# A change to a kernel

A Trainium2 kernel in Tile. Each change is traced through the code before it is run; then its result is given, and at the end why.

## The inputs

From the reference program:

~~~python
D_MODEL = 1024
BATCH = 1
SEQ = 256
DEPTH = 1
EPS = 1e-6
CONV_WIDTH = 4
N_BRANCHES = 3
GMLP_WIDTH = D_MODEL
GMLP_GROUPS = 8
GMLP_GROUP_DIM = GMLP_WIDTH // GMLP_GROUPS
GMLP_CHUNK = 128
LRU_WIDTH = D_MODEL
LRU_HEADS = 8
LRU_HEAD_DIM = LRU_WIDTH // LRU_HEADS
LRU_C = 8.0
SSD_WIDTH = D_MODEL
SSD_HEAD_DIM = 64
SSD_HEADS = SSD_WIDTH // SSD_HEAD_DIM
SSD_GROUPS = 4
SSD_HEADS_PER_GROUP = SSD_HEADS // SSD_GROUPS
SSD_STATE = 128
SSD_CHUNK = 128
SSD_CONV_DIM = SSD_WIDTH + 2 * SSD_GROUPS * SSD_STATE
MLP_HIDDEN = 4 * D_MODEL
GMLP_IN = 2 * GMLP_WIDTH
LRU_IN = 2 * LRU_WIDTH
SSD_IN = SSD_WIDTH + SSD_CONV_DIM + SSD_HEADS
GATE_IN = N_BRANCHES * D_MODEL
D_IN = GMLP_IN + LRU_IN + SSD_IN + GATE_IN
SPLIT_POINTS = (GMLP_IN,
                GMLP_IN + LRU_IN,
                GMLP_IN + LRU_IN + SSD_WIDTH,
                GMLP_IN + LRU_IN + SSD_WIDTH + SSD_CONV_DIM,
                GMLP_IN + LRU_IN + SSD_IN)
HEAD_DIM = 64
ATT_HEADS = 8
D_FF = 2816
def setup_inputs(seed=0):
    out = dict(first_inputs(seed))
    for name, value in second_inputs(seed + 1).items():
        if name != "x":
            out[name + "_2"] = value
    return out
def setup_inputs(seed=0):
    import zlib
    import numpy as np
    out = dict(_drawn_inputs(seed))
    spreads = {}
    factors = {'lru_b_r': 8.0,
     'lru_b_i': 6.653,
     'rwkv_w2_2': 2.798,
     'rwkv_k_k_2': 2.768,
     'rwkv_lnx_w_2': 3.679,
     'rwkv_lnx_b_2': 22.2,
     'ffn2_post_g_2': 3.543,
     'attn_out_g_2': 2.824,
     'rwkv_r_k_2': 2.892}
    for name, (base, spread) in spreads.items():
        noise = np.random.default_rng([zlib.crc32(name.encode()), seed]).standard_normal(out[name].shape)
        drawn = base * np.exp(spread * noise) if base else spread * noise
        out[name] = __import__('jax').numpy.asarray(drawn.astype(out[name].dtype))
    for name, factor in factors.items():
        out[name] = (out[name] * factor).astype(out[name].dtype)
    return out
~~~

## The kernel

This version passes the check below. Parts that the changes do not touch are left out, as marked.

~~~python
import numpy as np
from contextlib import ExitStack
import concourse.bass as bass
import concourse.tile as tile
from concourse import mybir
from concourse.masks import make_identity
from concourse._compat import with_exitstack
F = mybir.dt.float32
R = mybir.dt.float32r
I32 = mybir.dt.int32
AF = mybir.ActivationFunctionType
OP = mybir.AluOpType
P = 128
S = 256
D = 1024
class Core:
    def __init__(self, ctx, tc, slots=26, wraw=2, wsp=5):
        self.tc = tc
        self.nc = nc = tc.nc
        pool = lambda name, bufs: ctx.enter_context(tc.tile_pool(name=name, bufs=bufs))
        self.wrawp = pool("wraw", wraw)
        self.wspp = pool("wsp", wsp)
        self.cp = pool("cp", 1)
        self.bp = pool("bp", slots)
        self.sp = pool("sp", 1)
        self.dp = ctx.enter_context(tc.tile_pool(name="dp", bufs=1, space=bass.MemoryType.DRAM))
        self.ps = ctx.enter_context(tc.tile_pool(name="ps", bufs=8, space=bass.MemoryType.PSUM))
        self.n = 0
        self.ident = self.const([P, P], "ident")
# ... lines 30 to 32 left out
    def const(self, shape, name, dtype=F):
        return self.cp.tile(shape, dtype, name=name)
    def psum(self, name="b"):
        self.n += 1
        return self.ps.tile([P, 512], F, tag="b", name=f"{name}_{self.n}")
    def m4(self, shape, name, dtype=F):
        self.n += 1
        return self.bp.tile(shape, dtype, tag="m4", name=f"{name}_{self.n}")
    def m2(self, shape, name, dtype=F):
        self.n += 1
        return self.sp.tile(shape, dtype, tag="m2", name=f"{name}_{self.n}", bufs=8)
    def m1(self, shape, name, dtype=F):
        self.n += 1
        return self.sp.tile(shape, dtype, tag="m1", name=f"{name}_{self.n}", bufs=8)
    def sm(self, shape, name, dtype=F):
        self.n += 1
        return self.sp.tile(shape, dtype, tag="sm", name=f"{name}_{self.n}", bufs=16)
    def sT(self, shape, name, dtype=F):
        self.n += 1
        return self.sp.tile(shape, dtype, tag="sT", name=f"{name}_{self.n}", bufs=6)
    def fpair(self, name, dtype=F):
        return [self.m4([P, 4, S], f"{name}{i}", dtype) for i in range(2)]
    def fhl(self, name):
        return self.fpair(name + "h", R), self.fpair(name + "l", R)
    def wstream(self, w, r0, kt, c0, ncol):
        nc = self.nc
        self.n += 1
        raw = self.wrawp.tile([P, kt, ncol], F, tag="raw", name=f"raw_{self.n}")
        nc.sync.dma_start(raw, w[r0:r0 + kt * P, c0:c0 + ncol].rearrange("(k p) n -> p k n", p=P))
        out = []
        for j in range(kt * ncol // 1024):
            src = raw[:, :, j * P:(j + 1) * P] if kt == 8 else raw[:, j * kt // 2:(j + 1) * kt // 2]
            shp = [P, 8, P] if kt == 8 else [P, kt // 2, ncol]
            hi = self.wspp.tile(shp, R, tag="whi", name=f"whi_{self.n}_{j}")
            lo = self.wspp.tile(shp, R, tag="wlo", name=f"wlo_{self.n}_{j}")
# ... lines 68 to 71 left out
    def mm_f(self, out, w, x, m=P):
        nc = self.nc
        wh, wl = w
        xh, xl = x
        for k in range(8):
            a = wh[:, k, :m]
            bh, bl = xh[k // 4][:, k % 4, :], xl[k // 4][:, k % 4, :]
            nc.tensor.matmul(out, a, bh, start=k == 0, stop=False)
            nc.tensor.matmul(out, a, bl, start=False, stop=False)
            nc.tensor.matmul(out, wl[:, k, :m], bh, start=False, stop=k == 7)
    def mm_t(self, out, ah, al, w, k, c0, n, start, stop):
        nc = self.nc
        wh, wl = w
        nc.tensor.matmul(out, ah, wh[:, k, c0:c0 + n], start=start, stop=False)
        nc.tensor.matmul(out, ah, wl[:, k, c0:c0 + n], start=False, stop=False)
        nc.tensor.matmul(out, al, wh[:, k, c0:c0 + n], start=False, stop=stop)
    def split(self, hi, lo, src, eng=None):
        nc = self.nc
        nc.scalar.activation(hi, src, AF.Copy)
        (eng or nc.vector).tensor_tensor(lo, src, hi.bitcast(F), op=OP.subtract)
    def bcast(self, vec, n=D):
        g = self.m4([P, n], "gain")
        self.nc.gpsimd.dma_start(g, bass.AP(tensor=vec.tensor, offset=vec.offset, ap=[[0, P], [1, n]]))
        return g
    def proj_f(self, w, c0, x, then, width=256):
        units = self.wstream(w, 0, 8, c0, width)
        ps = self.psum("pf")
        for j in range(width // P):
            self.mm_f(ps[:, j * S:(j + 1) * S], units[j], x)
        then(ps)
    def proj_t(self, w, c0, x, then):
        xh, xl = x
        ps = [self.psum("pt") for _ in range(2)]
        for i in range(2):
            units = self.wstream(w, i * 512, 4, c0, 512)
            for tok in range(2):
                ts = slice(tok * P, (tok + 1) * P)
                for k in range(4):
                    self.mm_t(ps[tok], xh[i][:, k, ts], xl[i][:, k, ts], units[k // 2], k % 2, 0, 512,
                              i == 0 and k == 0, i == 1 and k == 3)
        for tok in range(2):
            then(ps[tok], tok)
    def junk(self, n):
        self.n += 1
        return self.sp.tile([P, n], mybir.dt.bfloat16, tag="junk", name=f"junk_{self.n}", bufs=1)
    def rstd_of(self, ss, n, eps, cols=1):
        nc = self.nc
        r = self.sm([P, cols], "rstd")
        nc.vector.tensor_scalar(r, ss, 1.0 / n, eps, op0=OP.mult, op1=OP.add)
        nc.gpsimd.tensor_tensor(r, r, self.neghalf[:, :cols], op=OP.pow)
        return r
    def sumsq(self, src, n=D):
        ss = self.sm([P, 1], "ss")
        self.nc.scalar.activation(self.junk(n), src, AF.Square, accum_out=ss)
        return ss
    def transposed(self, src, x, tok):
        nc = self.nc
        for q in range(2):
            tp = self.psum("tp")
            for i in range(4):
                nc.tensor.transpose(tp[:, i * P:(i + 1) * P], src[:, (q * 4 + i) * P:(q * 4 + i + 1) * P], self.ident)
            ts = slice(tok * P, (tok + 1) * P)
            self.split(x[0][q][:, :, ts], x[1][q][:, :, ts], tp.rearrange("p (k t) -> p k t", t=P))
    def norm_f(self, h, gain):
        x = self.fhl("x")
        for tok in range(2):
            r = self.rstd_of(self.sumsq(h[tok]), D, 1e-6)
            xn = self.m4([P, D], "xn")
            self.nc.vector.scalar_tensor_tensor(xn, h[tok], r, gain, op0=OP.mult, op1=OP.mult)
            self.transposed(xn, x, tok)
        return x
    def ffn_loop(self, n, up, wd):
        acc = [[self.psum("acc") for _ in range(2)] for _ in range(2)]
        prev = None
        def down(s, ah, al, d):
            for tok in range(2):
                ts = slice(tok * P, (tok + 1) * P)
                for c in range(2):
                    for k in range(2):
                        self.mm_t(acc[tok][c], ah[:, k, ts], al[:, k, ts], d[k], 0, c * 512, 512,
                                  s == 0 and k == 0, s == n - 1 and k == 1)
# ... lines 153 to 163 left out
    def ffn2nd(self, h, pre, wg, wu, wd, post, ff=2816):
# ... lines 165 to 167 left out
        gpost = self.bcast(post)
        def up(s):
            g = self.wstream(wg, 0, 8, s * 256, 256)
            u = self.wstream(wu, 0, 8, s * 256, 256)
# ... lines 172 to 184 left out
    def post_residual(self, h, acc, gpost, factor):
        nc = self.nc
        s2 = self.sm([P, 2], "ss2")
        for c in range(2):
            nc.scalar.activation(self.junk(512), acc[c], AF.Square, accum_out=s2[:, c:c + 1])
        ss = self.sm([P, 1], "ss")
        nc.vector.tensor_tensor(ss, s2[:, 0:1], s2[:, 1:2], op=OP.add)
        r = self.rstd_of(ss, D, 1e-6)
        f = self.m4([P, D], "xn")
        for c in range(2):
            cs = slice(c * 512, (c + 1) * 512)
            nc.vector.scalar_tensor_tensor(f[:, cs], acc[c], r, gpost[:, cs], op0=OP.mult, op1=OP.mult)
            if factor == 1.0:
                nc.vector.tensor_tensor(h[:, cs], h[:, cs], f[:, cs], op=OP.add)
            else:
                nc.vector.scalar_tensor_tensor(h[:, cs], f[:, cs], factor, h[:, cs], op0=OP.mult, op1=OP.add)
class Block1:
# ... lines 202 to 209 left out
        at = 0
# ... lines 211 to 241 left out
    def conv(self, ps, dst, fb, wcol, bcol, nb):
        nc = self.nc
        pr = self.par
        tap = lambda k: pr[:, wcol + k * nb + fb:wcol + k * nb + fb + 1]
        nc.scalar.activation(dst, ps, AF.Identity, scale=tap(3), bias=pr[:, bcol + fb:bcol + fb + 1])
        for k in (2, 1, 0):
            d = 3 - k
            nc.vector.scalar_tensor_tensor(dst[:, d:], ps[:, :S - d], tap(k), dst[:, d:], op0=OP.mult, op1=OP.add)
    def block1(self, h, a):
# ... lines 251 to 268 left out
            def out_then(ps, tok):
                hv = h[tok][:, n * 512:(n + 1) * 512]
                nc.vector.tensor_tensor(hv, ps, hv, op=OP.add)
            self.proj_t(a["w_out"], n * 512, mg, out_then)
        x = self.norm_f(h, gmlp)
        def up(s):
            u = self.wstream(a["w_mlp_up"], 0, 8, s * 256, 256)
            pu = self.psum("pu")
            for j in range(2):
                self.mm_f(pu[:, j * S:(j + 1) * S], u[j], x)
            sg = self.m2([P, 512], "sg")
            nc.scalar.activation(sg, pu, AF.Relu)
            nc.gpsimd.tensor_tensor(sg, sg, sg, op=OP.mult)
            return sg
# ... lines 283 to 290 left out
    def ssd(self, a, x):
# ... lines 292 to 320 left out
        csd = self.dp.tile([16, S], F, name="csd")
# ... lines 322 to 332 left out
        def stream_xbc(dst, chunks):
            for ch in chunks:
                def then(ps):
                    d = dst[:, (2 * ch) % 4:(2 * ch) % 4 + 2]
                    for j in range(2):
                        self.conv(ps[:, j * S:(j + 1) * S], d[:, j], 2 * ch + j, col["scw"], col["scb"], 16)
                    nc.scalar.activation(d, d, AF.Silu)
                self.proj_f(w_in, 5120 + ch * 256, x, then)
# ... lines 341 to 451 left out
                def xb_then(ps):
                    for j in range(2):
                        fb = 2 * ch + j
                        self.conv(ps[:, j * S:(j + 1) * S], xc[:, fb % 4], fb, col["lcw"], col["lcb"], 8)
# ... lines 456 to 537 left out
    def merge(self, a, x, branches):
# ... lines 539 to 542 left out
        for n, (b, yy, nm) in enumerate(branches):
            gts = self.fpair("gate")
            for ch in range(4):
                def gate_then(ps):
                    for j in range(2):
                        fb = 2 * ch + j
                        k = col["bg"] + b * 8 + fb
                        nc.scalar.activation(gts[fb // 4][:, fb % 4], ps[:, j * S:(j + 1) * S], AF.Sigmoid, bias=par[:, k:k + 1])
                self.proj_f(w_in, 7184 + b * 1024 + ch * 256, x, gate_then)
            for ch in range(4):
                def branch_then(ps):
                    bs = slice(2 * ch % 4, 2 * ch % 4 + 2)
                    m, g = merged[ch // 2][:, bs], gts[ch // 2][:, bs]
                    p3 = ps.rearrange("p (k t) -> p k t", t=S)
                    if n == 0:
                        nc.vector.tensor_tensor(m, p3, g, op=OP.mult)
                    else:
                        nc.vector.tensor_tensor(g, p3, g, op=OP.mult)
                        nc.gpsimd.tensor_tensor(m, m, g, op=OP.add)
                    if n == 2:
                        self.split(mg[0][ch // 2][:, bs], mg[1][ch // 2][:, bs], m)
                self.proj_f(a[nm], ch * 256, yy, branch_then)
        return mg
NEG = -1e30
CH = 64
NC = S // CH
class Block2:
    def mix2(self, h, a):
        nc = self.nc
        x = self.norm_f(h, self.bcast(a["mix_pre_g"]))
        mix = self.fhl("mix")
        self.rwkv(a, x, mix)
        self.attention(a, x, mix)
        w = a["w_out"]
        acc = [[self.psum("mo") for _ in range(2)] for _ in range(2)]
        for i in range(2):
            for n in range(2):
                units = self.wstream(w, i * 512, 4, n * 512, 512)
                for tok in range(2):
                    ts = slice(tok * P, (tok + 1) * P)
                    for k in range(4):
                        self.mm_t(acc[tok][n], mix[0][i][:, k, ts], mix[1][i][:, k, ts], units[k // 2], k % 2, 0, 512,
                                  i == 0 and k == 0, i == 1 and k == 3)
        gpost = self.bcast(a["mix_post_g"])
        for tok in range(2):
            self.post_residual(h[tok], acc[tok], gpost, 1.0)
    def attention(self, a, x, mix):
        nc = self.nc
        w = a["w_in"]
        rope = self.m1([P, 2, 2, 64], "rope")
        nc.sync.dma_start(rope, a["rope"].rearrange("c (t p) d -> p c t d", p=P))
        masks = self.m4([P, 2, 2, S], "masks")
        nc.sync.dma_start(masks, a["masks"].rearrange("c (t p) d -> p c t d", p=P))
        v = [self.m2([P, 512], f"v{t}") for t in range(2)]
        qkT = []
        for i in range(2):
            T = self.m4([P, 4, S], "qkT"[i:i + 1] + "T")
            qkT.append(T)
            def then(ps, tok):
                p4 = ps.rearrange("p (h s d) -> p h s d", s=2, d=32)
                c = rope[:, 0, tok].rearrange("p (s d) -> p s d", d=32).unsqueeze(1).to_broadcast([P, 8, 2, 32])
                q = self.m2([P, 512], "rq")
                q4 = q.rearrange("p (h s d) -> p h s d", s=2, d=32)
                t = self.m2([P, 512], "rt")
                t4 = t.rearrange("p (h s d) -> p h s d", s=2, d=32)
                nc.vector.tensor_tensor(q4, p4, c, op=OP.mult)
                for s in range(2):
                    sn = rope[:, 1, tok, s * 32:s * 32 + 32].unsqueeze(1).to_broadcast([P, 8, 32])
                    nc.vector.tensor_tensor(t4[:, :, s], p4[:, :, 1 - s], sn, op=OP.mult)
                nc.gpsimd.tensor_tensor(q, q, t, op=OP.add)
                tp = self.psum("qt")
                for b in range(4):
                    nc.tensor.transpose(tp[:, b * P:(b + 1) * P], q[:, b * P:(b + 1) * P], self.ident)
                nc.scalar.activation(T[:, :, tok * P:(tok + 1) * P], tp.rearrange("p (b t) -> p b t", t=P), AF.Copy,
                                     scale=0.125 if i == 0 else 1.0)
            self.proj_t(w, i * 512, x, then)
        self.proj_t(w, 1024, x, lambda ps, tok: nc.scalar.activation(v[tok], ps, AF.Copy))
        og = self.m2([P, 512], "og")
        g = a["attn_out_g"]
        nc.sync.dma_start(og, bass.AP(tensor=g.tensor, offset=g.offset, ap=[[0, P], [1, 512]]))
        qT, kT = qkT
        for qt in range(2):
            o = self.psum("o")
            den = self.sm([P, 2, 2, 2], "den")
            for bp in range(2):
                for e in range(2):
                    es = slice(64 * e, 64 * e + 64)
                    sc = self.psum("sc")
                    for j in range(2):
                        b = 2 * bp + j
                        nc.tensor.matmul(sc[:, j * S:(j + 1) * S], qT[es, b, qt * P:(qt + 1) * P], kT[es, b, :],
                                         start=True, stop=True)
                    p = self.m2([P, 2, S], "p")
                    mx = self.sm([P, 2], "mx")
                    nc.vector.tensor_tensor(p, sc.rearrange("p (j k) -> p j k", j=2),
                                            masks[:, 0, qt].unsqueeze(1).to_broadcast([P, 2, S]), op=OP.add)
                    nc.vector.tensor_reduce(mx, p, axis=mybir.AxisListType.X, op=OP.max)
                    nc.vector.tensor_scalar(mx, mx, -1.0, None, op0=OP.mult)
                    for j in range(2):
                        nc.scalar.activation(p[:, j], p[:, j], AF.Exp, bias=mx[:, j:j + 1])
                        nc.vector.scalar_tensor_tensor(p[:, j], p[:, j], 1.0, masks[:, 1, qt], op0=OP.mult, op1=OP.mult,
                                                       accum_out=den[:, bp, j, e:e + 1])
                    tp = self.psum("pT")
# ... lines 646 to 675 left out
    def rwkv(self, a, x, mix):
# ... lines 677 to 689 left out
        g2 = self.m2([P, 512], "g2")
        nc.sync.dma_start(g2, a["rwkv_g2"])
        masks = self.rwkv_masks()
        def shift(ps, dst, fb):
            nc.scalar.activation(dst, ps, AF.Copy, scale=c0[:, fb:fb + 1])
            nc.vector.scalar_tensor_tensor(dst[:, 1:], ps[:, :S - 1], pc("mp", fb), dst[:, 1:], op0=OP.mult, op1=OP.add)
            nc.vector.scalar_tensor_tensor(dst[:, :S - 1], ps[:, 1:], pc("mn", fb), dst[:, :S - 1], op0=OP.mult, op1=OP.add)
        u = self.m2([P, 2, S], "u")
        def lora_then(ps):
            for j in range(2):
                shift(ps[:, j * S:(j + 1) * S], u[:, j], 12 + j)
            nc.scalar.activation(u[:, 0], u[:, 0], AF.Tanh)
# ... lines 702 to 707 left out
        def stream(i):
            for ch in range(2):
                def then(ps):
                    for j in range(2):
                        shift(ps[:, j * S:(j + 1) * S], out[i][:, 2 * ch + j], 4 * i + 2 * ch + j)
                self.proj_f(w, 1536 + i * 512 + ch * 256, x, then)
# ... lines 714 to 743 left out
        KR = [[self.m4([P, 2, NC, 2, CH], f"KR{d}{q}") for q in range(2)] for d in range(2)]
        BK = [[self.m4([P, 2, NC, 2, CH], f"BK{d}{q}") for q in range(2)] for d in range(2)]
        WC = self.const([P, 2, 4, NC], "WC")
        ksum = self.m4([P, 4, S], "ksum")
        EXC = float(np.exp(-0.5))
        c5 = lambda t: t.rearrange("p b (c s) -> p b c s", s=CH)
        for d in range(2):
# ... lines 751 to 767 left out
            for q in range(2):
# ... lines 769 to 774 left out
                if d == 0:
                    cur, prv, edge = slice(1, CH), slice(0, CH - 1), slice(0, 1)
                else:
                    cur, prv, edge = slice(0, CH - 1), slice(1, CH), slice(CH - 1, CH)
                nc.vector.scalar_tensor_tensor(kr[:, :, :, 0, cur].rearrange("p b c s -> p (b c) s"),
                                               c5(kk)[:, bs, :, cur].rearrange("p b c s -> p (b c) s"), -1.0,
# ... lines 781 to 783 left out
            if d == 0:
                nc.gpsimd.tensor_copy(ksum, kd)
            else:
                nc.gpsimd.tensor_tensor(ksum, ksum, kd, op=OP.add)
        stream(2)
        fl = lambda t, q: t[:, 2 * q:2 * q + 2].rearrange("p b t -> p (b t)")
        nc.gpsimd.tensor_tensor(ksum, ksum, r, op=OP.mult)
        for b in range(4):
            nc.gpsimd.tensor_scalar(ksum[:, b], ksum[:, b], pc("rk", b), 0.5, op0=OP.mult, op1=OP.mult)
        bon = self.m4([P, 4, S], "bon")
        for q in range(2):
            ps = self.psum("bo")
            nc.tensor.matmul(ps, masks["heads"], fl(ksum, q), start=True, stop=True)
            nc.vector.tensor_tensor(fl(bon, q), ps, fl(v, q), op=OP.mult)
        UV = [[self.m4([P, 2, 2, NC, CH], f"UV{d}{q}") for q in range(2)] for d in range(2)]
        vs = self.m4([P, 4, S], "vs")
        v6 = lambda t: t.rearrange("p b (c o s) -> p b c o s", o=2, s=CH)
        for o in range(2):
            nc.gpsimd.tensor_copy(v6(vs)[:, :, :, o], v6(v)[:, :, :, 1 - o])
        for pr in range(2):
            for sw in range(2):
                tp = self.psum("vT")
                for b in range(4):
                    nc.tensor.transpose(tp[:, b * P:(b + 1) * P], (vs if sw else v)[:, b, pr * P:(pr + 1) * P], self.ident)
                t4 = tp.rearrange("p (b e d) -> p b e d", e=2, d=64)
                for e in range(2):
                    rows = slice(64, 128) if e == 0 else slice(0, 64)
                    c = 2 * pr + ((1 - sw) if e == 0 else sw)
                    for d in range(2):
                        for q in range(2):
                            if d == 0:
                                nc.scalar.activation(UV[d][q][rows, :, e, c], t4[rows, 2 * q:2 * q + 2, e], AF.Copy)
                            else:
                                nc.vector.tensor_copy(UV[d][q][rows, :, e, c], t4[rows, 2 * q:2 * q + 2, e])
        GK = [[self.m4([P, 2, 2, NC, CH], f"GK{d}{q}") for q in range(2)] for d in range(2)]
        GR = [[self.m4([P, 2, 2, NC, CH], f"GR{d}{q}") for q in range(2)] for d in range(2)]
        BKt = [[self.m4([P, 2, 2, NC, CH], f"BKt{d}{q}") for q in range(2)] for d in range(2)]
        MT = [self.m2([P, 16, 32], f"MT{d}") for d in range(2)]
        for d in range(2):
            for b in range(4):
                q, j = divmod(b, 2)
                for e in range(2):
                    es = slice(64 * e, 64 * e + 64)
                    ps = self.psum("gr")
                    for c in range(NC):
                        lh = BK[d][q][es, j, c].rearrange("p a s -> p (a s)")
                        nc.tensor.matmul(ps[:, c * P:(c + 1) * P], lh, KR[d][q][es, j, c].rearrange("p a s -> p (a s)"),
                                         start=True, stop=True)
                    for i, G in enumerate((GK, GR)):
                        nc.vector.tensor_tensor(G[d][q][:, j, e], ps.rearrange("p (c a s) -> p c a s", a=2, s=CH)[:, :, i],
                                                masks["gram"][:, d, i * CH:(i + 1) * CH].unsqueeze(1).to_broadcast([P, NC, CH]),
                                                op=OP.mult)
                    for hb in range(2):
                        qs = slice(64 * e + 32 * hb, 64 * e + 32 * hb + 32)
                        nc.gpsimd.tensor_copy(MT[d][qs, 4 * b:4 * b + 4], GK[d][q][qs, j, e, :, 32 * hb:32 * hb + 32])
                    tp = self.psum("bkT")
                    for c in range(NC):
                        src = BK[d][q][es, j, c].rearrange("p a s -> p (a s)")
                        nc.tensor.transpose(tp[:, c * 64:(c + 1) * 64], src, self.ident[es, es])
                    nc.scalar.activation(BKt[d][q][:, j, e], tp[:, :S].rearrange("p (c k) -> p c k", k=CH), AF.Copy)
        XT = [self.inverse(d, MT[d], GK[d], masks) for d in range(2)]
        for d in range(2):
            for c0_ in range(0, NC, 2):
                ps = self.psum("pv")
                for ci in range(2):
                    c = c0_ + ci
                    for b in range(4):
                        q, j = divmod(b, 2)
                        for e in range(2):
                            ks = slice(64 - 64 * e, 128 - 64 * e)
                            es = slice(64 * e, 64 * e + 64)
                            nc.tensor.matmul(ps[es, (ci * 4 + b) * CH:(ci * 4 + b + 1) * CH], GK[d][q][ks, j, e, c],
                                             UV[d][q][ks, j, e, c], start=True, stop=True)
                for e in range(2):
                    es = slice(64 * e, 64 * e + 64)
                    p4 = ps[es].rearrange("p (c b v) -> p b c v", c=2, b=4)
                    for q in range(2):
                        nc.scalar.activation(UV[d][q][es, :, e, c0_:c0_ + 2], p4[:, 2 * q:2 * q + 2], AF.Copy)
        ST = [[self.sT([P, 4, CH], f"S{d}{i}") for i in range(NC)] for d in range(2)]
        for step in range(NC):
            for d in range(2):
                c = step if d == 0 else NC - 1 - step
                s0 = ST[d][step]
                urow = lambda e, b: UV[d][b // 2][64 * e:64 * e + 64, b % 2, e, c]
                rsb = None
                if step:
                    ps = self.psum("R")
                    for b in range(4):
                        q, j = divmod(b, 2)
                        for e in range(2):
                            es = slice(64 * e, 64 * e + 64)
                            nc.tensor.matmul(ps[es, b * CH:(b + 1) * CH], KR[d][q][es, j, c, 0], s0[es, b], start=True, stop=True)
                    rsb = self.m1([P, 4, CH], "rsb")
                    for e in range(2):
                        es = slice(64 * e, 64 * e + 64)
                        for q in range(2):
                            nc.vector.tensor_tensor(rsb[es, 2 * q:2 * q + 2],
                                                    ps[es, q * P:(q + 1) * P].rearrange("p (b v) -> p b v", v=CH),
                                                    UV[d][q][es, :, e, c], op=OP.add)
                ps = self.psum("U")
                for b in range(4):
                    for e in range(2):
                        es = slice(64 * e, 64 * e + 64)
                        nc.tensor.matmul(ps[es, b * CH:(b + 1) * CH], XT[d][es, 4 * b + c], rsb[es, b] if step else urow(e, b), start=True, stop=True)
                for e in range(2):
                    es = slice(64 * e, 64 * e + 64)
# ... lines 890 to 892 left out
                if step < NC - 1:
# ... lines 894 to 901 left out
                    p3 = ps[:, :S].rearrange("p (b v) -> p b v", v=CH)
                    wc = WC[:, d, :, c].unsqueeze(2).to_broadcast([P, 4, CH])
                    if step == 0:
                        nc.vector.tensor_tensor(s1, p3, wc, op=OP.mult)
                    else:
                        nc.vector.tensor_tensor(s1, p3, s0, op=OP.add)
                        nc.vector.tensor_tensor(s1, s1, wc, op=OP.mult)
        y = self.m4([P, 4, S], "y")
        for q in range(2):
            po, pst = self.psum("Y"), self.psum("Ys")
            for j in range(2):
                b = 2 * q + j
                for c in range(NC):
                    cols = slice(j * S + c * CH, j * S + (c + 1) * CH)
                    for d in range(2):
                        for e in range(2):
                            es = slice(64 * e, 64 * e + 64)
                            nc.tensor.matmul(po[es, cols], UV[d][q][:, j, e, c], GR[d][q][:, j, e, c], start=d == 0, stop=d == 1)
                    have = [d for d in range(2) if (c if d == 0 else NC - 1 - c) > 0]
                    for d in have:
                        for e in range(2):
                            es = slice(64 * e, 64 * e + 64)
                            nc.tensor.matmul(pst[es, cols], ST[d][c if d == 0 else NC - 1 - c][es, b], KR[d][q][es, j, c, 1],
                                             start=d == have[0], stop=d == have[-1])
            yq = y[:, 2 * q:2 * q + 2].rearrange("p b t -> p (b t)")
            nc.scalar.activation(yq, po, AF.Copy)
            nc.vector.tensor_tensor(yq, pst, yq, op=OP.add)
        gd = self.m1([P, S], "gd")
        def gd_then(ps):
            shift(ps[:, :S], gd, 14)
            nc.scalar.activation(gd, gd, AF.Sigmoid)
        self.proj_f(w, 1536 + 1792, x, gd_then, width=128)
        g = self.m4([P, 4, S], "g")
        for q in range(2):
            ps = self.psum("g")
            for j in range(2):
                b = 2 * q + j
                nc.tensor.matmul(ps[:, j * S:(j + 1) * S], g2[:, b * P:(b + 1) * P], gd, start=True, stop=True)
            nc.scalar.activation(g[:, 2 * q:2 * q + 2].rearrange("p b t -> p (b t)"), ps, AF.Copy)
        yc = self.m4([P, 4, S], "yc")
        ysq = self.m4([P, 4, S], "ysq")
        for q in range(2):
            ps = self.psum("mu")
            nc.tensor.matmul(ps, masks["mean"], fl(y, q), start=True, stop=True)
            nc.vector.tensor_tensor(fl(yc, q), fl(y, q), ps, op=OP.subtract)
            nc.scalar.activation(fl(ysq, q), fl(yc, q), AF.Square)
            ps = self.psum("va")
            nc.tensor.matmul(ps, masks["mean"], fl(ysq, q), start=True, stop=True)
            nc.vector.tensor_scalar(fl(ysq, q), ps, 64e-5, None, op0=OP.add)
        nc.scalar.activation(ysq, ysq, AF.Sqrt)
# ... lines 952 to 956 left out
        nc.vector.tensor_tensor(yc, yc, g, op=OP.mult)
        self.split(mix[0][1], mix[1][1], yc)
    def rwkv_masks(self):
        nc = self.nc
        m = {}
        sel = lambda t, pat, base, cm: nc.gpsimd.affine_select(out=t, in_=t, compare_op=OP.is_ge, fill=0.0, base=base,
                                                                pattern=pat, channel_multiplier=cm)
        gram = self.m1([P, 2, P], "gram")
        nc.gpsimd.memset(gram, 1.0)
        for half in range(2):
            t = gram[64 * half:64 * half + 64]
            sel(t[:, 0, :64], [[1, 64]], -1, -1)
            sel(t[:, 0, 64:], [[1, 64]], 0, -1)
            sel(t[:, 1, :64], [[-1, 64]], -1, 1)
            sel(t[:, 1, 64:], [[-1, 64]], 0, 1)
        m["gram"] = gram
        i32 = self.sm([P, 32], "i32")
        for quad in range(4):
            nc.gpsimd.tensor_copy(i32[32 * quad:32 * quad + 32], self.ident[32 * quad:32 * quad + 32, 32 * quad:32 * quad + 32])
        m["eye"] = i32
        blk = []
        for l in range(6):
            b = 1 << l
            t = self.m1([P, 32], f"blk{l}")
            nc.gpsimd.memset(t, 1.0)
            if b < 32:
                for quad in range(4):
                    tv = t[32 * quad:32 * quad + 32].rearrange("p (n s) -> p n s", s=b)
                    sel(tv, [[-b, 32 // b], [0, b]], 0, 1)
                    sel(tv, [[b, 32 // b], [0, b]], b - 1, -1)
            blk.append(t)
        lev = self.m1([P, 5, 32], "lev")
        for l in range(5):
            nc.gpsimd.tensor_tensor(lev[:, l], blk[l + 1], blk[l], op=OP.subtract)
        m["lev"] = lev
        first = []
        for d in range(2):
            t = self.m1([P, S], f"first{d}")
            nc.gpsimd.memset(t, 1.0)
            e = 0 if d == 0 else CH - 1
            nc.gpsimd.memset(t.rearrange("p (c s) -> p c s", s=CH)[:, :, e:e + 1], 0.0)
            first.append(t)
        m["first"] = first
        heads = self.const([P, P], "heads")
        mean = self.const([P, P], "mean")
        for t, val in ((heads, 1.0), (mean, 1.0 / 64)):
            nc.gpsimd.memset(t, 0.0)
            for e in range(2):
                nc.gpsimd.memset(t[64 * e:64 * e + 64, 64 * e:64 * e + 64], val)
        m["heads"], m["mean"] = heads, mean
        return m
    def inverse(self, d, MT, GK, masks):
        nc = self.nc
        lev = masks["lev"]
        bl = lambda t: t.unsqueeze(1).to_broadcast([P, 16, 32])
        X = self.m2([P, 16, 32], f"X{d}")
        Y = self.m2([P, 16, 32], f"Y{d}")
        nc.vector.tensor_tensor(Y, MT, bl(lev[:, 0]), op=OP.mult)
        nc.vector.tensor_tensor(Y, Y, bl(masks["eye"]), op=OP.add)
        nc.vector.transpose(X.rearrange("p n s -> p (n s)"), Y.rearrange("p n s -> p (n s)"))
        quads = [slice(32 * i, 32 * i + 32) for i in range(4)]
        v3 = lambda ps: ps.rearrange("p (n s) -> p n s", s=32)
        def prod(lhsT, rhs):
            ps = v3(self.psum("inv"))
            for n in range(16):
                for qs in quads:
                    nc.tensor.matmul(ps[qs, n], lhsT[qs, n], rhs[qs, n], start=True, stop=True)
            return ps
        for l in range(1, 5):
            ML = self.m2([P, 16, 32], f"ML{d}")
            nc.gpsimd.tensor_tensor(ML, MT, bl(lev[:, l]), op=OP.mult)
            Z = self.m2([P, 16, 32], f"Z{d}")
            nc.scalar.activation(Z, prod(ML, X), AF.Copy)
            px = prod(Y, Z)
            py = prod(Z, Y)
            nc.vector.tensor_tensor(X, px, X, op=OP.add)
            nc.vector.tensor_tensor(Y, py, Y, op=OP.add)
        XT = self.m4([P, 16, CH], f"XT{d}")
        nc.gpsimd.memset(XT, 0.0)
        for e in range(2):
            for hb in range(2):
                qs = slice(64 * e + 32 * hb, 64 * e + 32 * hb + 32)
                nc.gpsimd.tensor_copy(XT[qs, :, 32 * hb:32 * hb + 32], Y[qs])
        sb, tb = (0, 1) if d == 0 else (1, 0)
        ps = v3(self.psum("m21"))
        for n in range(16):
            b, c = divmod(n, 4)
            for e in range(2):
                ss = slice(64 * e + 32 * sb, 64 * e + 32 * sb + 32)
                ts = slice(64 * e + 32 * tb, 64 * e + 32 * tb + 32)
                nc.tensor.matmul(ps[ts, n], GK[b // 2][ss, b % 2, e, c, 32 * tb:32 * tb + 32], X[ss, n], start=True, stop=True)
        Z = self.m2([P, 16, 32], f"Zm{d}")
        for e in range(2):
            ts = slice(64 * e + 32 * tb, 64 * e + 32 * tb + 32)
            nc.scalar.activation(Z[ts], ps[ts], AF.Copy)
        ps = v3(self.psum("l21"))
        for n in range(16):
            for e in range(2):
                ss = slice(64 * e + 32 * sb, 64 * e + 32 * sb + 32)
                ts = slice(64 * e + 32 * tb, 64 * e + 32 * tb + 32)
                nc.tensor.matmul(ps[ss, n], Z[ts, n], Y[ts, n], start=True, stop=True)
        for e in range(2):
            ss = slice(64 * e + 32 * sb, 64 * e + 32 * sb + 32)
            nc.vector.tensor_copy(XT[ss, :, 32 * tb:32 * tb + 32], ps[ss])
        return XT
class Whole(Core, Block1, Block2):
    pass
@with_exitstack
def tile_kernel(ctx, tc, a, out):
    nc = tc.nc
    k = Whole(ctx, tc)
    h = [k.const([P, D], f"h{i}") for i in range(2)]
    x = a["x"]
    for i in range(2):
        nc.sync.dma_start(h[i], x[i * P:(i + 1) * P])
    k.block1(h, a)
    b = {n[:-2]: v for n, v in a.items() if n.endswith("_2")}
    b["rope"], b["masks"] = a["rope"], a["masks"]
    f = lambda i: [b[f"ffn{i}_{n}"] for n in ("pre_g", "w_gate", "w_up", "w_down", "post_g")]
    k.ffn2nd(h, *f(1))
    k.mix2(h, b)
    k.ffn2nd(h, *f(2))
    for i in range(2):
        nc.sync.dma_start(out[i * P:(i + 1) * P], h[i])
def shape_constants():
    pos = np.arange(S, dtype=np.float32)
    inv = np.float32(10000.0) ** (-np.arange(0, 64, 2, dtype=np.float32) / np.float32(64))
    ang = pos[:, None] * inv[None]
    c, s = np.cos(ang), np.sin(ang)
    rope = np.stack([np.concatenate([c, c], 1), np.concatenate([-s, s], 1)]).astype(np.float32)
    i = np.arange(S)
    df = np.abs(i[:, None] - i[None])
    m = (df <= 64).astype(np.float32) + (df % 4 == 0) + (df % 16 == 0)
    return rope, np.stack([np.where(m > 0, 0.0, NEG), m]).astype(np.float32)
def kernel(**inputs):
    from concourse import bacc as _bacc
# ... lines 1093 to 1103 left out
    for name, v in arrays.items():
        key = f"in_{name}_dram"
        aps[name] = nc.dram_tensor(key, v.shape, _mybir.dt.from_np(v.dtype), kind="ExternalInput").ap()
        feed[key] = v
    out = nc.dram_tensor("out_0_dram", (S, D), _mybir.dt.float32, kind="ExternalOutput").ap()
# ... lines 1109 to 1113 left out
~~~

## The check

Each version is built for the chip and then run in the instruction-level simulator with its race detector on. The run must end, and the outputs must be finite and agree with the reference within bounds. A version can fail by a data race, a semaphore race, a deadlock, NaN or inf, wrong values, a read of memory that it has not written, or a refusal by the build. The simulator fills memory that was never written with NaN and refuses most reads of bytes that still belong to an earlier tile. Tile gives a tile its slot at its first write; tiles of one tag take their slots in the order in which the code first writes them, while other ready work may be reordered; a deadlock over slots is found when the kernel is built.

## Change 1, to the kernel above

~~~diff
--- before.py
+++ after.py
@@ -818,7 +818,7 @@
         GK = [[self.m4([P, 2, 2, NC, CH], f"GK{d}{q}") for q in range(2)] for d in range(2)]
         GR = [[self.m4([P, 2, 2, NC, CH], f"GR{d}{q}") for q in range(2)] for d in range(2)]
         BKt = [[self.m4([P, 2, 2, NC, CH], f"BKt{d}{q}") for q in range(2)] for d in range(2)]
-        MT = [self.m2([P, 16, 32], f"MT{d}") for d in range(2)]
+        MT = self.m4([P, 32, 32], "MT")
         for d in range(2):
             for b in range(4):
                 q, j = divmod(b, 2)
@@ -833,15 +833,18 @@
                         nc.vector.tensor_tensor(G[d][q][:, j, e], ps.rearrange("p (c a s) -> p c a s", a=2, s=CH)[:, :, i],
                                                 masks["gram"][:, d, i * CH:(i + 1) * CH].unsqueeze(1).to_broadcast([P, NC, CH]),
                                                 op=OP.mult)
-                    for hb in range(2):
-                        qs = slice(64 * e + 32 * hb, 64 * e + 32 * hb + 32)
-                        nc.gpsimd.tensor_copy(MT[d][qs, 4 * b:4 * b + 4], GK[d][q][qs, j, e, :, 32 * hb:32 * hb + 32])
+                    if j == 1:
+                        for hb in range(2):
+                            qs = slice(64 * e + 32 * hb, 64 * e + 32 * hb + 32)
+                            n0 = 16 * d + 8 * q
+                            nc.gpsimd.tensor_copy(MT[qs, n0:n0 + 8].rearrange("p (j c) s -> p j c s", j=2),
+                                                  GK[d][q][qs, :, e, :, 32 * hb:32 * hb + 32])
                     tp = self.psum("bkT")
                     for c in range(NC):
                         src = BK[d][q][es, j, c].rearrange("p a s -> p (a s)")
                         nc.tensor.transpose(tp[:, c * 64:(c + 1) * 64], src, self.ident[es, es])
                     nc.scalar.activation(BKt[d][q][:, j, e], tp[:, :S].rearrange("p (c k) -> p c k", k=CH), AF.Copy)
-        XT = [self.inverse(d, MT[d], GK[d], masks) for d in range(2)]
+        XT = self.inverse(MT, GK)
         for d in range(2):
             for c0_ in range(0, NC, 2):
                 ps = self.psum("pv")
@@ -970,25 +973,6 @@
             sel(t[:, 1, :64], [[-1, 64]], -1, 1)
             sel(t[:, 1, 64:], [[-1, 64]], 0, 1)
         m["gram"] = gram
-        i32 = self.sm([P, 32], "i32")
-        for quad in range(4):
-            nc.gpsimd.tensor_copy(i32[32 * quad:32 * quad + 32], self.ident[32 * quad:32 * quad + 32, 32 * quad:32 * quad + 32])
-        m["eye"] = i32
-        blk = []
-        for l in range(6):
-            b = 1 << l
-            t = self.m1([P, 32], f"blk{l}")
-            nc.gpsimd.memset(t, 1.0)
-            if b < 32:
-                for quad in range(4):
-                    tv = t[32 * quad:32 * quad + 32].rearrange("p (n s) -> p n s", s=b)
-                    sel(tv, [[-b, 32 // b], [0, b]], 0, 1)
-                    sel(tv, [[b, 32 // b], [0, b]], b - 1, -1)
-            blk.append(t)
-        lev = self.m1([P, 5, 32], "lev")
-        for l in range(5):
-            nc.gpsimd.tensor_tensor(lev[:, l], blk[l + 1], blk[l], op=OP.subtract)
-        m["lev"] = lev
         first = []
         for d in range(2):
             t = self.m1([P, S], f"first{d}")
@@ -1005,60 +989,58 @@
                 nc.gpsimd.memset(t[64 * e:64 * e + 64, 64 * e:64 * e + 64], val)
         m["heads"], m["mean"] = heads, mean
         return m
-    def inverse(self, d, MT, GK, masks):
-        nc = self.nc
-        lev = masks["lev"]
-        bl = lambda t: t.unsqueeze(1).to_broadcast([P, 16, 32])
-        X = self.m2([P, 16, 32], f"X{d}")
-        Y = self.m2([P, 16, 32], f"Y{d}")
-        nc.vector.tensor_tensor(Y, MT, bl(lev[:, 0]), op=OP.mult)
-        nc.vector.tensor_tensor(Y, Y, bl(masks["eye"]), op=OP.add)
-        nc.vector.transpose(X.rearrange("p n s -> p (n s)"), Y.rearrange("p n s -> p (n s)"))
-        quads = [slice(32 * i, 32 * i + 32) for i in range(4)]
+    def inverse(self, MT, GK):
+        nc = self.nc
+        flat = lambda t: t.rearrange("p a b -> p (a b)")
+        up = self.m2([P, 16, 32], "up")
+        nc.vector.transpose(flat(up), flat(MT[:, 16:]))
+        nc.gpsimd.tensor_copy(MT[:, 16:], up)
+        N = self.m4([P, 32, 32], "N")
+        nc.vector.transpose(N, MT.rearrange("p n f -> p f n"))
+        X = self.m4([P, 32, 32], "X")
+        nc.gpsimd.memset(X, 0.0)
+        nc.gpsimd.memset(flat(X)[:, ::33], 1.0)
+        tmp = self.m4([P, D], "tmp")
+        for j in range(31):
+            r, w = 31 - j, j + 1
+            t = tmp[:, :r * w].rearrange("p (r w) -> p r w", w=w)
+            nc.vector.tensor_tensor(t, N[:, j + 1:, j:j + 1].to_broadcast([P, r, w]),
+                                    X[:, j:j + 1, :w].to_broadcast([P, r, w]), op=OP.mult)
+            nc.vector.tensor_tensor(X[:, j + 1:, :w], X[:, j + 1:, :w], t, op=OP.add)
+        A = self.m4([P, 32, 32], "A")
+        nc.vector.transpose(A.rearrange("p n f -> p f n"), X)
+        B = self.m4([P, 32, 32], "B")
+        nc.vector.transpose(flat(B), flat(A))
+        out = []
         v3 = lambda ps: ps.rearrange("p (n s) -> p n s", s=32)
-        def prod(lhsT, rhs):
-            ps = v3(self.psum("inv"))
+        for d in range(2):
+            ns = slice(16 * d, 16 * d + 16)
+            Y, Xd = ((A, B) if d == 0 else (B, A))
+            Y, Xd = Y[:, ns], Xd[:, ns]
+            XT = self.m4([P, 16, CH], f"XT{d}")
+            out.append(XT)
+            sb, tb = (0, 1) if d == 0 else (1, 0)
+            half = lambda e, hb: slice(64 * e + 32 * hb, 64 * e + 32 * hb + 32)
+            for e in range(2):
+                for hb in range(2):
+                    nc.gpsimd.tensor_copy(XT[half(e, hb), :, 32 * hb:32 * hb + 32], Y[half(e, hb)])
+                nc.gpsimd.memset(XT[half(e, tb), :, 32 * sb:32 * sb + 32], 0.0)
+            ps = v3(self.psum("m21"))
             for n in range(16):
-                for qs in quads:
-                    nc.tensor.matmul(ps[qs, n], lhsT[qs, n], rhs[qs, n], start=True, stop=True)
-            return ps
-        for l in range(1, 5):
-            ML = self.m2([P, 16, 32], f"ML{d}")
-            nc.gpsimd.tensor_tensor(ML, MT, bl(lev[:, l]), op=OP.mult)
-            Z = self.m2([P, 16, 32], f"Z{d}")
-            nc.scalar.activation(Z, prod(ML, X), AF.Copy)
-            px = prod(Y, Z)
-            py = prod(Z, Y)
-            nc.vector.tensor_tensor(X, px, X, op=OP.add)
-            nc.vector.tensor_tensor(Y, py, Y, op=OP.add)
-        XT = self.m4([P, 16, CH], f"XT{d}")
-        nc.gpsimd.memset(XT, 0.0)
-        for e in range(2):
-            for hb in range(2):
-                qs = slice(64 * e + 32 * hb, 64 * e + 32 * hb + 32)
-                nc.gpsimd.tensor_copy(XT[qs, :, 32 * hb:32 * hb + 32], Y[qs])
-        sb, tb = (0, 1) if d == 0 else (1, 0)
-        ps = v3(self.psum("m21"))
-        for n in range(16):
-            b, c = divmod(n, 4)
+                b, c = divmod(n, 4)
+                for e in range(2):
+                    nc.tensor.matmul(ps[half(e, tb), n], GK[d][b // 2][half(e, sb), b % 2, e, c, 32 * tb:32 * tb + 32],
+                                     Xd[half(e, sb), n], start=True, stop=True)
+            Z = self.m2([P, 16, 32], f"Zm{d}")
             for e in range(2):
-                ss = slice(64 * e + 32 * sb, 64 * e + 32 * sb + 32)
-                ts = slice(64 * e + 32 * tb, 64 * e + 32 * tb + 32)
-                nc.tensor.matmul(ps[ts, n], GK[b // 2][ss, b % 2, e, c, 32 * tb:32 * tb + 32], X[ss, n], start=True, stop=True)
-        Z = self.m2([P, 16, 32], f"Zm{d}")
-        for e in range(2):
-            ts = slice(64 * e + 32 * tb, 64 * e + 32 * tb + 32)
-            nc.scalar.activation(Z[ts], ps[ts], AF.Copy)
-        ps = v3(self.psum("l21"))
-        for n in range(16):
+                nc.scalar.activation(Z[half(e, tb)], ps[half(e, tb)], AF.Copy)
+            ps = v3(self.psum("l21"))
+            for n in range(16):
+                for e in range(2):
+                    nc.tensor.matmul(ps[half(e, sb), n], Z[half(e, tb), n], Y[half(e, tb), n], start=True, stop=True)
             for e in range(2):
-                ss = slice(64 * e + 32 * sb, 64 * e + 32 * sb + 32)
-                ts = slice(64 * e + 32 * tb, 64 * e + 32 * tb + 32)
-                nc.tensor.matmul(ps[ss, n], Z[ts, n], Y[ts, n], start=True, stop=True)
-        for e in range(2):
-            ss = slice(64 * e + 32 * sb, 64 * e + 32 * sb + 32)
-            nc.vector.tensor_copy(XT[ss, :, 32 * tb:32 * tb + 32], ps[ss])
-        return XT
+                nc.vector.tensor_copy(XT[half(e, sb), :, 32 * tb:32 * tb + 32], ps[half(e, sb)])
+        return out
 class Whole(Core, Block1, Block2):
     pass
 @with_exitstack
~~~

### Trace

1. The diff, in order.
 - `MT` goes from two `m2` tiles (tag of 8) to one `m4` tile `[P, 32, 32]`, 4 KiB, tag `m4`.
 - The gpsimd copy into `MT` runs only at `j == 1`, two `j` at once, into rows `n0 = 16*d + 8*q`.
 - `XT = self.inverse(MT, GK)` replaces two calls.
 - `rwkv_masks` loses `i32` (`sm`), the six `blk` and `lev` (`m1`).
 - `inverse` is rewritten: `up` and `Zm{d}` in `m2`; `N`, `X`, `tmp`, `A`, `B`, `XT0`, `XT1` in `m4`; PSUM tiles `m21` and `l21` remain, `inv` goes.

2. Indices of the `MT` copy. At d=0, b=1, q=0: n0=0, destination `MT[qs, 0:8]` viewed `[32, 2, 4, 32]`, source `GK[0][0][qs, :, e, :, ...]` also `[32, 2, 4, 32]`. Position 4j+c equals the old 4b+c. At b=3, n0=8; at d=1, b=3, n0=24, end 32. Is the j=0 half of `GK` written by then? For both `e` it was written in iteration b-1, and Tile orders the read. Four row groups and four column groups fill all of `MT`. Closed.

3. Removed masks. `lev` and `eye` had printed readers only in the old `inverse`, and the new one takes no `masks`. `gram`, `first`, `heads` and `mean` are still returned.

4. Algebra. `gram` keeps s>p for d=0 and s<p for d=1; `up` transposes the d=1 blocks, so every block is strictly upper. `nc.vector.transpose(N, MT.rearrange("p n f -> p f n"))` gives N[n, f, p] = MT[p, n, f] inside each quadrant, strictly lower with matrix n on its own partition.
 Loop: j=0 has r=31, w=1; j=15 has r=16, w=16, 256 elements; j=30 has r=1, w=31. All fit `tmp`'s 1024. Each trip adds N[i,j]·X[j,:] to later rows, giving (I-N)^-1.
 `flat(X)[:, ::33]` touches 0, 33, ..., 1023, the 32 diagonal places. `A` is the transpose with n back in the free dimension, and `B` its blockwise transpose. For d=0 the old Y is `A`; for d=1 the extra transpose swaps the two, as `(B, A)` does. The values agree.

5. Coverage of `XT`, with no full memset now. Rows `sb` get columns `sb` from `Y` and `tb` from `l21`; rows `tb` get columns `tb` from `Y` and `sb` from the memset. All four parts are written. The Trainium skill describes the Vector transpose as 32×32 blocks; it does not say whether its operands may be strided three-dimensional patterns, so that remains a small build risk.

6. Do the `m4` slots suffice? `Whole(ctx, tc)` takes `slots=26`. Live before the `gr` loop:
 - `x`: two `fpair`s, 4 tiles, still read by `self.proj_f(w, 1536 + 1792, x, gd_then, width=128)` and by attention.
 - `KR` 4, read up to `y`; `BK` 4; `UV` 4, read at `y`.
 - `bon` 1, whose reader must be among the lines left out.
 That is 17. `v`, `vs` and `ksum` show no later printed reader and are not counted.

7. The loop, in slots.
 - d=0, q=0: `GK`, `GR`, `BKt` make 20, `MT` makes 21; `BK[0][0]` ends, 20.
 - d=0, q=1: 23, then 22.
 - d=1, q=0: 25, then 24.
 - d=1, q=1: `GK`, `GR` make 26; `BKt[1][1]` would be the 27th.
 Is that already stuck? `BK[1][1]` needs only its gram matmuls and the transposes into four `bkT` tiles. These can hold 4 PSUM banks while `gr` rotates through the other 4. The last transpose releases `BK[1][1]`, so `BKt[1][1]` can get its slot. Not a necessary cycle.

8. After the loop: x 4 + KR 4 + UV 4 + bon 1 + GK 4 + GR 4 + BKt 4 + MT 1 = 26, every slot. `BKt`'s readers are not printed; its tiles are filled solely for later use, and the state update lies in the lines left out.
 Next first write in `m4` is `N`. Who can give it a slot?
 - `MT` ends only after the transpose that writes `N`.
 - `GK[d]` ends after `m21` and `pv`. `m21` reads `Xd`, which is `A` or `B`, made from `N` and `X`.
 - `pv` does not need `X`, but `GK` would still lack its `m21` read.
 - `KR`, `GR`, `UV`, `BKt` end in the scan or at `y`, after `XT`.
 - `x` ends in attention, whose PSUM tiles share tag `b` and come after `m21` in first-write order.
 Nothing can free a slot before `N`.

9. Would a tile fewer in the count rescue it? Suppose `bon` were not held: base 25 with `MT`. `N` takes the 26th, `MT` ends, `X` takes that slot, and `tmp` has none. `tmp` is needed together with `N` and `X` at j=0, so the base without `MT` must be at most 23. It is 25 by step 8, or 24 without `bon`. The gap does not hang on one uncertain tile.

10. Does the passing version's own count contradict this? After its loop it held 25, without `MT`. `XT0` took the 26th; `XT1` lacked a slot, but `m21` of d=0 did not depend on `XT1`, and `pv` for d=0 could run and release `GK[0]`. The old inverse worked in `m2` tiles, so `m21` never waited for an `m4` slot. The constant 26 is consistent with that.

11. Remaining places. `m2` falls from `MT`, `X`, `Y`, `ML`, `Z` tiles to `up` and `Zm`, so it loosens. PSUM use falls. `m21` and `l21` write the same row groups as before, each in its own bank. Pool instructions on shared tiles are ordered by Tile. No race appears.

12. Weighing. The arithmetic and coverage hold, but six more `m4` tiles are requested where the passing code had one free slot, and `N`, from which `A` and `B` are made, waits for a slot that is released only by its own transpose, by consumers of `A` and `B`, or by work ordered behind `m21`. This is met at build time, before any value exists. The forecast is a slot deadlock; the residual doubt is the unseen readers of `BKt` and `bon`.

Verdict before the run: it deadlocks (chance of passing: 7 in 100).

### Result

The version deadlocked.

~~~text
DeadlockException: Deadlock detected!
Tile whi_741_0_9281 (needed by I-9283, InstActivation from kernel.py::68) is waiting for a slot of tag 'whi' of pool 'wsp' (bufs=5); all of that tag's slots are held by whi_712_0_9106, whi_730_0_9186, whi_730_1_9190, whi_731_0_9220, whi_731_1_9224.
Tile raw_751_9373 (needed by I-9374, InstDMACopy from kernel.py::61) is waiting for a slot of tag 'raw' of pool 'wraw' (bufs=2); all of that tag's slots are held by raw_741_9279, raw_742_9313.
Tile N_655_8410 (needed by I-8411, InstStreamTranspose from kernel.py::999) is waiting for a slot of tag 'm4' of pool 'bp' (bufs=26); all of that tag's slots are held by BKt00_617_8178, BKt01_618_8179, BKt10_619_8180, BKt11_620_8181, GK00_609_8170, GK01_610_8171, GK10_611_8172, GK11_612_8173, GR00_613_8174, GR01_614_8175, GR10_615_8176, GR11_616_8177, KR00_580_7899, KR01_581_7900, KR10_582_7901, KR11_583_7902, MT_621_8182, UV00_600_8111, UV01_601_8112, UV10_602_8113, UV11_603_8114, bon_597_8104, xh0_521_7409, xh1_522_7410, xl0_523_7411, xl1_524_7412.
If the tiles on a line above must be live at the same time, raise bufs= for their tag or give some of them another tag.
  line 1091, in kernel: with _tile.TileContext(nc) as tc:
~~~

## Trying a fix

Step 8 found it: `N_655_8410` waits in `m4`, whose 26 holders include `MT_621_8182` and the same x, KR, UV, bon, GK, GR and BKt tiles. The `whi` and `raw` lines name later streaming, not this cycle. The seven tiles of `inverse` need slots elsewhere.

~~~diff
--- before.py
+++ after.py
@@ -996,10 +996,10 @@
         nc.vector.transpose(flat(up), flat(MT[:, 16:]))
         nc.gpsimd.tensor_copy(MT[:, 16:], up)
-        N = self.m4([P, 32, 32], "N")
+        N = self.wspp.tile([P, 32, 32], F, tag="whi", name="invN")
         nc.vector.transpose(N, MT.rearrange("p n f -> p f n"))
-        X = self.m4([P, 32, 32], "X")
+        X = self.wspp.tile([P, 32, 32], F, tag="wlo", name="invX")
         nc.gpsimd.memset(X, 0.0)
         nc.gpsimd.memset(flat(X)[:, ::33], 1.0)
-        tmp = self.m4([P, D], "tmp")
+        tmp = self.wspp.tile([P, D], F, tag="whi", name="invtmp")
         for j in range(31):
             r, w = 31 - j, j + 1
@@ -1008,7 +1008,7 @@
                                     X[:, j:j + 1, :w].to_broadcast([P, r, w]), op=OP.mult)
             nc.vector.tensor_tensor(X[:, j + 1:, :w], X[:, j + 1:, :w], t, op=OP.add)
-        A = self.m4([P, 32, 32], "A")
+        A = self.wspp.tile([P, 32, 32], F, tag="wlo", name="invA")
         nc.vector.transpose(A.rearrange("p n f -> p f n"), X)
-        B = self.m4([P, 32, 32], "B")
+        B = self.wspp.tile([P, 32, 32], F, tag="wlo", name="invB")
         nc.vector.transpose(flat(B), flat(A))
         out = []
@@ -1018,5 +1018,5 @@
             Y, Xd = ((A, B) if d == 0 else (B, A))
             Y, Xd = Y[:, ns], Xd[:, ns]
-            XT = self.m4([P, 16, CH], f"XT{d}")
+            XT = self.wspp.tile([P, 16, CH], F, tag="whi", name=f"invXT{d}")
             out.append(XT)
             sb, tb = (0, 1) if d == 0 else (1, 0)
~~~

The seven 4 KiB tiles fit the existing weight slots: `N`, `tmp`, `XT0`, `XT1` need four of five `whi`, and `X`, `A`, `B` three of five `wlo`. Earlier streams finish first and the `gd` stream comes after the scan, so no cycle remains and space does not grow. The loop's tight `BKt11` count already got through. The strided Vector transposes, whose values have not yet been checked, remain the main risk. Chance of passing: 77 in 100.

The patched version passed the check.

The run confirms the cure in the simulator, and that the strided transposes give right values; the patched version was not run on a chip. The patch gives up weight slots: later streams wait behind these tiles, and `XT0` and `XT1` hold two `whi` slots through the scan. "The seven tiles of `inverse` need slots elsewhere" says too much: once `N` moves, `MT` ends, and its `m4` slot could hold `XT0`.

## Why change 1 failed

The deciding rule is stated under the check: a tile takes its slot at its first write, and tiles of one tag are first written in code order. `bufs`, the tile's own or else the pool's, fixes the number of slots of a tag. A first write that finds no slot free needs a holder whose last readers can all run before it: without its result, and without a slot that comes, in the order of a tag, after it or after a tile that waits for it. The last readers of `x` need no result of `N`, but step 8 holds them by the order of the PSUM tag `b`, behind `m21`. Before the change the scratch of `inverse` lay in `m2`, so the readers that release `GK` did not wait for an `m4` slot.

On a chip. The build stops while the instructions are being ordered, so no program exists and nothing reaches a chip.

The trace in hindsight. Step 8 decided it: its count of 26 and its first stuck tile, `N`, hold against the message. Step 9's margin holds too: at most 23 tiles could be held without `MT` beside `N`, `X` and `tmp`, against 25.

Steps 6 and 8 inferred from left-out lines that `bon` and `BKt` were still held; the message lists both. That `v`, `vs` and `ksum` had ended is also borne out, as none is listed. Step 5's doubt over strided transpose operands did not come true: the patched version keeps those transposes and passes. The trace named no second fault, and the run showed none.

To carry over. When a rewrite moves scratch into a tag of long-lived tiles, list every tile still held at each new first write, and ask whether all the last readers of some holder can run before that write, counting both the results they need and the order of first writes within every tag.
